# A change to a kernel

A Trainium2 kernel in Tile for eight cores. Each change is traced through the code before it is run; then its result is given, and at the end why.

## The reference

~~~python
import jax, jax.numpy as jnp
from jax import lax
import numpy as np
D_MODEL = 1024
BATCH = 1
SEQ = 1024
DEPTH = 1
CHUNK = 64
LEFT_CHUNKS = 8
BAND = (LEFT_CHUNKS + 1) * CHUNK
ATT_HEADS = 8
ATT_HEAD_DIM = 64
ATT_WIDTH = ATT_HEADS * ATT_HEAD_DIM
MAX_REL = 128
LRU_WIDTH = D_MODEL
LRU_BLOCKS = 16
LRU_BLOCK = LRU_WIDTH // LRU_BLOCKS
CONV_WIDTH = 4
LRU_C = 8.0
D_FF = 2816
N_SUB = 3
EPS = 1e-6
PROJ_SIZES = (ATT_WIDTH, ATT_WIDTH, ATT_WIDTH, LRU_WIDTH, LRU_WIDTH, D_MODEL, D_MODEL)
PROJ_WIDTH = sum(PROJ_SIZES)
kernel_name = "hybrid_chunked_attn_rglru_macaron_block"
def rmsnorm(x, g):
    xf = x.astype(jnp.float32)
    y = xf * lax.rsqrt(jnp.mean(xf * xf, axis=-1, keepdims=True) + EPS)
    return (y * g.astype(jnp.float32)).astype(x.dtype)
def modulate(h, shift, scale):
    return h * (1 + scale[:, None, :]) + shift[:, None, :]
def swiglu(h, w_gu, w_down):
    g, u = jnp.split(h @ w_gu, 2, axis=-1)
    return (jax.nn.silu(g) * u) @ w_down
def chunked_attention(q, k, v, rel_bias):
    b, s, _ = q.shape
    nc = s // CHUNK
    q = q.reshape(b, nc, CHUNK, ATT_HEADS, ATT_HEAD_DIM)
    k = k.reshape(b, nc, CHUNK, ATT_HEADS, ATT_HEAD_DIM)
    v = v.reshape(b, nc, CHUNK, ATT_HEADS, ATT_HEAD_DIM)
    pad = ((0, 0), (LEFT_CHUNKS, 0), (0, 0), (0, 0), (0, 0))
    kp, vp = jnp.pad(k, pad), jnp.pad(v, pad)
    kb = jnp.concatenate([kp[:, j:j + nc] for j in range(LEFT_CHUNKS + 1)], axis=2)
    vb = jnp.concatenate([vp[:, j:j + nc] for j in range(LEFT_CHUNKS + 1)], axis=2)
    scores = jnp.einsum('bnqhd,bnkhd->bhnqk', q, kb).astype(jnp.float32) * (ATT_HEAD_DIM ** -0.5)
    qi = jnp.arange(CHUNK)[:, None]
    kj = jnp.arange(BAND)[None, :]
    rel = jnp.clip(qi - kj + LEFT_CHUNKS * CHUNK, -MAX_REL, MAX_REL) + MAX_REL
    bias = rel_bias.astype(jnp.float32)[:, rel]
    scores = scores + bias[None, :, None, :, :]
    valid = (jnp.arange(nc)[:, None] - LEFT_CHUNKS + jnp.arange(BAND)[None, :] // CHUNK) >= 0
    scores = jnp.where(valid[None, None, :, None, :], scores, jnp.finfo(jnp.float32).min)
    p = jax.nn.softmax(scores, axis=-1).astype(v.dtype)
    out = jnp.einsum('bhnqk,bnkhd->bnqhd', p, vb)
    return out.reshape(b, s, ATT_WIDTH)
def causal_depthwise_conv(x, w, bias):
    rhs = w[:, None, :]
    y = lax.conv_general_dilated(x, rhs, window_strides=(1,), padding=[(CONV_WIDTH - 1, 0)],
                                 dimension_numbers=('NWC', 'WIO', 'NWC'),
                                 feature_group_count=x.shape[-1])
    return y + bias
def block_diag_linear(x, w, bias):
    b, s, _ = x.shape
    xb = x.reshape(b, s, LRU_BLOCKS, LRU_BLOCK)
    return jnp.einsum('bsnk,nkj->bsnj', xb, w).reshape(b, s, LRU_WIDTH) + bias
def rg_lru(x, w_a, b_a, w_x, b_x, lam):
    r = jax.nn.sigmoid(block_diag_linear(x, w_a, b_a).astype(jnp.float32))
    i = jax.nn.sigmoid(block_diag_linear(x, w_x, b_x).astype(jnp.float32))
    log_a = -LRU_C * r * jax.nn.softplus(-lam.astype(jnp.float32))
    a = jnp.exp(log_a)
    mult = jnp.sqrt(-jnp.expm1(2.0 * log_a))
    u = mult * (i * x.astype(jnp.float32))
    def combine(left, right):
        a1, b1 = left
        a2, b2 = right
        return a1 * a2, a2 * b1 + b2
    _, h = lax.associative_scan(combine, (a, u), axis=1)
    return h.astype(x.dtype)
def mixer(h, w_in, rel_bias, conv_w, conv_b, lru_wa, lru_ba, lru_wx, lru_bx, lru_lambda,
          w_att_o, w_rec_o, w_out):
    proj = h @ w_in
    idx = [int(v) for v in np.cumsum(PROJ_SIZES)[:-1]]
    q, k, v, xr, yr, g_att, g_rec = jnp.split(proj, idx, axis=-1)
    att = chunked_attention(q, k, v, rel_bias) @ w_att_o
    xr = causal_depthwise_conv(xr, conv_w, conv_b)
    rec = (rg_lru(xr, lru_wa, lru_ba, lru_wx, lru_bx, lru_lambda) * jax.nn.gelu(yr)) @ w_rec_o
    merged = jax.nn.sigmoid(g_att) * att + jax.nn.sigmoid(g_rec) * rec
    return merged @ w_out
def sandwich(x, fn, g_pre, g_post, shift, scale, gate, res_w):
    h = modulate(rmsnorm(x, g_pre), shift, scale)
    y = rmsnorm(fn(h), g_post)
    return x + res_w * gate[:, None, :] * y
def setup_float32(seed: int = 0) -> dict:
    key = jax.random.key(0)
    ks = jax.random.split(key, 24)
    L, D, F, W = DEPTH, D_MODEL, D_FF, LRU_WIDTH
    nrm = lambda k, shape, fan_in: jax.random.normal(k, shape, jnp.float32) * (fan_in ** -0.5)
    u = jax.random.uniform(ks[20], (L, W), jnp.float32, 0.9, 0.999)
    p = u ** (1.0 / LRU_C)
    lam = jnp.log(p) - jnp.log1p(-p)
    return {
        "x": jax.random.normal(ks[0], (BATCH, SEQ, D), jnp.float32),
        "c": jax.random.normal(ks[1], (BATCH, D), jnp.float32),
        "w_ada": nrm(ks[2], (L, D, N_SUB * 3 * D), D) * 0.5,
        "b_ada": 0.02 * jax.random.normal(ks[3], (L, N_SUB * 3 * D), jnp.float32),
        "norm_pre": 1.0 + 0.05 * jax.random.normal(ks[4], (L, N_SUB, D), jnp.float32),
        "norm_post": 1.0 + 0.05 * jax.random.normal(ks[5], (L, N_SUB, D), jnp.float32),
        "ffn1_w_gu": nrm(ks[6], (L, D, 2 * F), D),
        "ffn1_w_down": nrm(ks[7], (L, F, D), F),
        "w_in": nrm(ks[8], (L, D, PROJ_WIDTH), D),
        "rel_bias": 0.5 * jax.random.normal(ks[9], (L, ATT_HEADS, 2 * MAX_REL + 1), jnp.float32),
        "conv_w": nrm(ks[10], (L, CONV_WIDTH, W), CONV_WIDTH),
        "conv_b": 0.02 * jax.random.normal(ks[11], (L, W), jnp.float32),
        "lru_wa": nrm(ks[12], (L, LRU_BLOCKS, LRU_BLOCK, LRU_BLOCK), LRU_BLOCK),
        "lru_ba": 0.02 * jax.random.normal(ks[13], (L, W), jnp.float32),
        "lru_wx": nrm(ks[14], (L, LRU_BLOCKS, LRU_BLOCK, LRU_BLOCK), LRU_BLOCK),
        "lru_bx": 0.02 * jax.random.normal(ks[15], (L, W), jnp.float32),
        "lru_lambda": lam,
        "w_att_o": nrm(ks[16], (L, ATT_WIDTH, D), ATT_WIDTH),
        "w_rec_o": nrm(ks[17], (L, W, D), W),
        "w_out": nrm(ks[18], (L, D, D), D),
        "ffn2_w_gu": nrm(ks[19], (L, D, 2 * F), D),
        "ffn2_w_down": nrm(ks[21], (L, F, D), F),
    }
def reference_float32(x, c, w_ada, b_ada, norm_pre, norm_post, ffn1_w_gu, ffn1_w_down, w_in, rel_bias,
              conv_w, conv_b, lru_wa, lru_ba, lru_wx, lru_bx, lru_lambda, w_att_o, w_rec_o,
              w_out, ffn2_w_gu, ffn2_w_down):
    b = x.shape[0]
    c_act = jax.nn.silu(c)
    for l in range(DEPTH):
        mod = (c_act @ w_ada[l] + b_ada[l]).reshape(b, N_SUB, 3, D_MODEL)
        ffn1 = lambda h: swiglu(h, ffn1_w_gu[l], ffn1_w_down[l])
        mix = lambda h: mixer(h, w_in[l], rel_bias[l], conv_w[l], conv_b[l], lru_wa[l], lru_ba[l],
                              lru_wx[l], lru_bx[l], lru_lambda[l], w_att_o[l], w_rec_o[l], w_out[l])
        ffn2 = lambda h: swiglu(h, ffn2_w_gu[l], ffn2_w_down[l])
        x = sandwich(x, ffn1, norm_pre[l, 0], norm_post[l, 0], mod[:, 0, 0], mod[:, 0, 1], mod[:, 0, 2], 0.5)
        x = sandwich(x, mix, norm_pre[l, 1], norm_post[l, 1], mod[:, 1, 0], mod[:, 1, 1], mod[:, 1, 2], 1.0)
        x = sandwich(x, ffn2, norm_pre[l, 2], norm_post[l, 2], mod[:, 2, 0], mod[:, 2, 1], mod[:, 2, 2], 0.5)
    return x
_drawn_inputs = setup_float32
def setup_float32(seed=0):
    import zlib
    import numpy as np
    out = dict(_drawn_inputs(seed))
    spreads = {}
    factors = {'norm_post': 3.156, 'rel_bias': 3.193, 'conv_b': 3.043, 'lru_ba': 26.935, 'lru_bx': 8.0}
    for name, (base, spread) in spreads.items():
        noise = np.random.default_rng([zlib.crc32(name.encode()), seed]).standard_normal(out[name].shape)
        drawn = base * np.exp(spread * noise) if base else spread * noise
        out[name] = __import__('jax').numpy.asarray(drawn.astype(out[name].dtype))
    for name, factor in factors.items():
        out[name] = (out[name] * factor).astype(out[name].dtype)
    return out
def setup_inputs():
    return {k: jnp.asarray(v).astype(jnp.bfloat16) for k, v in setup_float32(0).items()}
def reference(**inputs):
    out = reference_float32(**{k: v.astype(jnp.float32) for k, v in inputs.items()})
    return jax.tree.map(lambda v: v.astype(jnp.bfloat16), out)
~~~

## The kernel

This version passes the check below. Parts that the changes do not touch are left out, as marked.

~~~python
import concourse.bass as bass
from concourse import mybir
BF = mybir.dt.bfloat16
F32 = mybir.dt.float32
ACTF = mybir.ActivationFunctionType
ALU = mybir.AluOpType
AX = mybir.AxisListType
EIGHT = ("core_a", "core_b", "hbm")
D = 1024
DFF = 2816
FL = DFF // 8
EPS = 1e-6
# ... lines 13 to 24 left out
        "lru_bx": (None, EIGHT),
        "lru_lambda": (None, EIGHT),
    }
def kernel(tc, ins, outs):
    nc = tc.nc
    out = outs[0]
    GROUP = [list(range(8))]
    pid = nc.sync.partition_id()
    from contextlib import ExitStack
    with ExitStack() as es:
        P = lambda name, bufs=1, **k: es.enter_context(tc.sbuf_pool(name=name, bufs=bufs, **k))
        dst = P("dst")
        cst = P("cst")
        wts = P("wts")
        reg = P("reg")
        work = P("work", 2)
        psum = es.enter_context(tc.psum_pool(name="mm", bufs=4))
        psum2 = es.enter_context(tc.psum_pool(name="mm2", bufs=2))
        es.enter_context(tc.manual_schedule(engines={mybir.EngineType.PE}))
        hta = dst.tile([128, 8, 8, 128], BF, name="hta")
        htb = dst.tile([128, 8, 8, 128], BF, name="htb")
        ract = dst.tile([128, 22, 128], BF, name="ract")
        rrec = dst.tile([128, 8, 128], BF, name="rrec")
        rg = dst.tile([128, 8, 256], BF, name="rg")
        ratt = dst.tile([128, 4, 128], BF, name="ratt")
        rmod0 = dst.tile([128, 8, 16], F32, name="rmod0")
        rmod1 = dst.tile([128, 8, 56], F32, name="rmod1")
        def after(dma, *insts):
# ... lines 53 to 58 stand in the diff
        nc.scalar.dma_start(out=ccol[:], in_=ins["c"][0].rearrange("(p o) -> p o", o=1))
        rb = cst.tile([1, 257], BF, name="rb")
        rflip = cst.tile([128, 2], BF, name="rflip")
        ada = wts.tile([128, 9216], BF, name="ada", tag="A")
        nc.sync.dma_start(out=ada[:, 0:2048], in_=ins["w_ada"][0][:, 0:2048])
        vrow = cst.tile([128, 128], BF, name="vrow")
        nc.scalar.dma_start(out=vrow[0:72, :], in_=ins["b_ada"][0].rearrange("(j p) -> j p", p=128))
        nc.scalar.dma_start(out=vrow[72:96, :], in_=ins["norm_pre"][0].rearrange("s (j p) -> (s j) p", p=128))
        def load_gu(name):
            g = wts.tile([128, 8, FL], BF, name=name + "g", tag="wg")
# ... lines 69 to 83 stand in the diff
        winb = wts.tile([128, 8, 320], BF, name="winb")
        win = ins["w_in"][0]
        def load_win(dst_ap, base, n):
            d = nc.sync.dma_start(out=dst_ap, in_=win[:, bass.ds(pid * n + base, n)].rearrange("(k p) f -> p k f", p=128))
            after(d, lastac)
        def load_mixer():
            load_win(wina[:, :, 128:256], 1536, 128)
            load_win(wina[:, :, 0:64], 0, 64)
            load_win(wina[:, :, 64:128], 512, 64)
            load_win(wina[:, :, 256:384], 2560, 128)
            load_win(winb[:, :, 0:64], 1024, 64)
            load_win(winb[:, :, 64:192], 3584, 128)
            load_win(winb[:, :, 192:320], 4608, 128)
        ident = cst.tile([128, 128], BF, name="ident")
        anti = cst.tile([128, 128], BF, name="anti")
        halfi = cst.tile([128, 128], BF, name="halfi")
        ones = cst.tile([128, 128], BF, name="ones")
        nhalf = cst.tile([128, 1], F32, name="nhalf")
        warm = cst.tile([128, 1], F32, name="warm")
        nc.vector.memset(nhalf[:], -0.5)
        nc.scalar.activation(out=warm[:], in_=nhalf[:], func=ACTF.Silu)
        nc.vector.memset(ident[:], 0.0)
        nc.vector.memset(ones[:], 1.0)
        nc.vector.memset(anti[:], 0.0)
        nc.vector.memset(halfi[:], 0.0)
        for t, v, pat, base in ((ident, 1.0, -1, 0), (anti, 1.0, 1, -127), (halfi, 0.5, -1, 0)):
            nc.gpsimd.affine_select(out=t[:], in_=t[:], compare_op=ALU.not_equal, fill=v, base=base,
                                    pattern=[[pat, 128]], channel_multiplier=1)
# ... lines 112 to 114 left out
        def load_small():
            nc.sync.dma_start(out=rflip[:], in_=ins["rel_bias"][0, 0, 0:256].rearrange("(a p) -> p a", p=128))
            nc.sync.dma_start(out=rb[:], in_=ins["rel_bias"][0])
            nc.sync.dma_start(out=vrow2[0:4, :], in_=ins["conv_w"][0])
            for i, n in enumerate(["conv_b", "lru_ba", "lru_bx", "lru_lambda"]):
                nc.sync.dma_start(out=vrow2[4 + i:5 + i, :], in_=ins[n][:, :])
            nc.gpsimd.memset(wab[:], 0.0)
            nc.gpsimd.memset(wxb[:], 0.0)
            for b in range(2):
                s = slice(64 * b, 64 * b + 64)
                nc.sync.dma_start(out=wab[s, s], in_=ins["lru_wa"][0, b])
                nc.sync.dma_start(out=wxb[s, s], in_=ins["lru_wx"][0, b])
        def position_bias():
# ... lines 128 to 135 left out
            hankel = bass.AP(tensor=rdram, offset=0, ap=[[1, 128], [1, 640]])
            nc.sync.dma_start(out=bh[:], in_=hankel)
        es.enter_context(tc.collective(
            replica_groups=GROUP,
            shared_outs=[hta[:], htb[:], ract[:], rrec[:], rg[:], ratt[:], rmod0[:], rmod1[:]],
# ... lines 141 to 144 left out
        def send(dst_ap, src_ap, acq, **kw):
            s = next(semi)
            inc = cc.remote_dma_broadcast_einops(dst_ap, src_ap, remote_sem=s, **kw)
            cc.wait_inc(s, inc, acquire=[acq])
        def rsqrt(ms):
            r = work.tile([128, 1], F32, name="rstd")
            nc.gpsimd.tensor_tensor(out=r[:], in0=ms, in1=nhalf[:], op=ALU.pow)
            return r
        PIECES = (0, 1, 2, 3)
        def keep_warm(n):
            pw = psum2.tile([128, 512], F32, name="pw", tag="ps")
            for i in range(n):
                nc.tensor.matmul(pw[:], lhsT=ident[:], rhs=xb0[:, 0:512], start=True, stop=True)
        def transposes(srcs, scl, shf, hsrc, ht):
            last = []
            for n, j in enumerate(PIECES):
                pt = psum.tile([128, 2, 128], F32, name="ptn", tag="mm")
                for k in range(2):
                    kk = 2 * j + k
                    for i, (xs, dg) in enumerate(srcs):
                        nc.tensor.matmul(pt[:, k, :], lhsT=xs[:, kk * 128:(kk + 1) * 128], rhs=dg[:], start=(i == 0), stop=(i == len(srcs) - 1))
                if scl is None:
                    eng = nc.scalar.copy if n % 2 else nc.vector.tensor_copy
                    last.append(eng(out=hsrc[:, 2 * j:2 * j + 2, :], in_=pt[:]))
                else:
                    for k in range(2):
# ... lines 171 to 173 left out
                        if n % 2:
                            last.append(nc.scalar.activation(out=o, in_=pt[:, k, :], func=ACTF.Identity, scale=sc, bias=sf))
                        else:
                            last.append(nc.vector.tensor_scalar(out=o, in0=pt[:, k, :], scalar1=sc, scalar2=sf, op0=ALU.mult, op1=ALU.add))
                dv = ht[:, :, 2 * j:2 * j + 2, :]
                send(dv.rearrange("p r k t -> p r (k t)"), hsrc[:, 2 * j:2 * j + 2, :].rearrange("p k t -> p (k t)"), dv,
                     repeat="R p f -> S p R f")
            return last
        cact = cst.tile([128, 1], BF, name="cact")
        nc.scalar.activation(out=cact[:], in_=ccol[:], func=ACTF.Silu)
        hs0 = work.tile([128, 8, 128], BF, name="hs", tag="hs", bufs=1)
        junk = work.tile([128, 1024], BF, name="junk", tag="junk", bufs=1)
        ss0 = cst.tile([128, 1], F32, name="ss0")
        nc.scalar.activation(out=junk[:], in_=xb0[:], func=ACTF.Square, accum_out=ss0[:])
        sxx = cst.tile([128, 1], F32, name="sxx0")
        nc.vector.tensor_scalar(out=sxx[:], in0=ss0[:], scalar1=1.0 / D, scalar2=EPS, op0=ALU.mult, op1=ALU.add)
        r0 = rsqrt(sxx[:])
        dg0 = work.tile([128, 128], BF, name="dgn")
        nc.vector.tensor_scalar_mul(out=dg0[:], in0=ident[:], scalar1=r0[:])
        def ada_piece(j0, j1, rm):
            n = j1 - j0
            pm = psum.tile([128, n], F32, name="pm", tag="mm")
            for j in range(n):
                nc.tensor.matmul(pm[:, j:j + 1], lhsT=ada[:, (j0 + j) * 128:(j0 + j + 1) * 128], rhs=cact[:], start=True, stop=True)
            sm = cst.tile([128, n], F32, name=f"sm{j0}")
            cp = nc.vector.tensor_copy(out=sm[:], in_=pm[:])
            send(rm[:], sm[:], rm[:], repeat="R p f -> S p R f")
# ... lines 201 to 206 stand in the diff
        def bulk1():
            d = nc.sync.dma_start(out=ada[:, 2048:9216], in_=ins["w_ada"][0][:, 2048:9216])
            after(d, *arrived)
            load_small()
            return load_down("ffn1_w_down", *arrived)
        wreco = wts.tile([128, 8, 1024], BF, name="wreco")
        watto = wts.tile([128, 4, 1024], BF, name="watto")
        pvec = psum.tile([128, 128], F32, name="pvec", tag="mm")
        nc.tensor.matmul(pvec[:, 0:120], lhsT=vrow[0:120, :], rhs=ident[0:120, 0:120], start=True, stop=True)
        vec = cst.tile([128, 128], F32, name="vec")
        nc.vector.tensor_copy(out=vec[:, 0:120], in_=pvec[:, 0:120])
        def mod_finish(j0, j1, rm):
            nc.vector.tensor_reduce(out=mod[:, j0:j1], in_=rm[:].rearrange("p r j -> p j r"), axis=AX.X, op=ALU.add)
            nc.vector.tensor_add(out=mod[:, j0:j1], in0=mod[:, j0:j1], in1=vec[:, j0:j1])
        scl = [scl0] + [cst.tile([128, 8], F32, name=f"scl{s}") for s in (1, 2)]
        gcol = [cst.tile([128, 8], F32, name=f"gcol{s}") for s in range(3)]
        grow = [cst.tile([128, 1024], BF, name=f"grow{s}") for s in range(3)]
        shf = [mod[:, 24 * s:24 * s + 8] for s in range(3)]
        def mk_scl(s):
            nc.vector.scalar_tensor_tensor(out=scl[s][:], in0=mod[:, 24 * s + 8:24 * s + 16], scalar=1.0,
                                           in1=vec[:, 72 + 8 * s:80 + 8 * s], op0=ALU.add, op1=ALU.mult)
        def mk_gate(s):
            nc.vector.scalar_tensor_tensor(out=gcol[s][:], in0=mod[:, 24 * s + 16:24 * s + 24], scalar=(0.5, 1.0, 0.5)[s],
                                           in1=vec[:, 96 + 8 * s:104 + 8 * s], op0=ALU.mult, op1=ALU.mult)
            dgg = work.tile([128, 8, 128], BF, name="dgg", tag="junk", bufs=1)
            nc.vector.tensor_tensor(out=dgg[:], in0=ident[:].unsqueeze(1).to_broadcast([128, 8, 128]),
                                    in1=gcol[s][:].unsqueeze(2).to_broadcast([128, 8, 128]), op=ALU.mult)
            pb = psum2.tile([128, 1024], F32, name="pb", tag="ps")
            for h in range(2):
                nc.tensor.matmul(pb[:, h * 512:(h + 1) * 512], lhsT=ones[:], rhs=dgg[:, 4 * h:4 * h + 4, :], start=True, stop=True)
            nc.scalar.copy(out=grow[s][:], in_=pb[:])
        mod_finish(0, 16, rmod0)
        mk_scl(0)
        for k in range(8):
                v = hta[:, :, k, :]
                i = nc.vector.tensor_scalar(out=v, in0=v, scalar1=scl[0][:, k:k + 1], scalar2=shf[0][:, k:k + 1], op0=ALU.mult, op1=ALU.add)
                if k == 0:
                    arrived.append(i)
        wd1 = bulk1()
        dcw = cst.tile([128, 4, 128], BF, name="dcw")
        hba = cst.tile([128, 2], F32, name="hba")
        sp = cst.tile([128, 1], F32, name="sp")
        ch = cst.tile([128, 1], F32, name="ch")
        nch = cst.tile([128, 1], F32, name="nch")
        def lru_vectors():
            pvec = psum.tile([128, 128], F32, name="pvec", tag="mm")
            nc.tensor.matmul(pvec[:, 0:8], lhsT=vrow2[:], rhs=ident[0:8, 0:8], start=True, stop=True)
            nc.vector.tensor_copy(out=vec[:, 120:128], in_=pvec[:, 0:8])
            for j in range(4):
                nc.vector.tensor_scalar_mul(out=dcw[:, j, :], in0=ident[:], scalar1=vec[:, 120 + j:121 + j])
# ... lines 257 to 265 stand in the diff
                m = (t1 - t0) * 16
# ... lines 267 to 277 stand in the diff
                    nc.scalar.activation(out=sg[0:m, :], in_=pg[h][0:m, :], func=ACTF.Silu)
                    la = nc.vector.tensor_tensor(out=ac[0:m, h * 512:(h + 1) * 512], in0=pu[0:m, h, :], in1=sg[0:m, :], op=ALU.mult)
                dv = ract[:, t0:t1, :]
                send(dv, ac[0:m].rearrange("p (s f) -> p s f", s=8), dv, rearrange="R (t q) S f -> S (R q) t f", sizes=dict(q=16))
            return la
        def ffn_down(wd, hook=None):
            py = [psum.tile([128, 512], F32, name="py", tag="mm") for _ in range(2)]
            for i, (t0, t1, h) in enumerate(((0, 8, 0), (8, 16, 0), (0, 16, 1), (16, 22, 0), (16, 22, 1))):
                for t in range(t0, t1):
                    nc.tensor.matmul(py[h][:], lhsT=ract[:, t, :], rhs=wd[:, t, h * 512:(h + 1) * 512], start=(t == 0), stop=(t == 21))
                if hook is not None:
                    hook(i)
            return py
        def norm_chain(py, s, x_f, x_b, sxx, xname, final=False):
            ssy = work.tile([128, 2], F32, name="ssy", bufs=1)
            syy = work.tile([128, 2], F32, name="syy", bufs=1)
            sxy = work.tile([128, 2], F32, name="sxy", bufs=1)
            yg = work.tile([128, 1024], BF, name="yg", bufs=1)
            sy0 = work.tile([128, 1], F32, name="sy0", bufs=1)
            hcs = [slice(h * 512, (h + 1) * 512) for h in range(2)]
            def sq_y(h):
                junk = work.tile([128, 512], BF, name="junka", tag="junka")
                nc.scalar.activation(out=junk[:], in_=py[h][:], func=ACTF.Square, accum_out=ssy[:, h:h + 1])
            def gated(h):
                return nc.vector.tensor_tensor(out=yg[:, hcs[h]], in0=py[h][:], in1=grow[s][:, hcs[h]], op=ALU.mult)
            def cross(h):
                junk = work.tile([128, 512], BF, name="junkv", tag="junkv")
                nc.vector.scalar_tensor_tensor(out=junk[:], in0=yg[:, hcs[h]], scalar=2.0 / D, in1=x_b[:, hcs[h]],
                                               op0=ALU.mult, op1=ALU.mult, accum_out=sxy[:, h:h + 1])
            def sq_yg(h):
                junk = work.tile([128, 512], BF, name="junka", tag="junka")
                nc.scalar.activation(out=junk[:], in_=yg[:, hcs[h]], func=ACTF.Square, accum_out=syy[:, h:h + 1])
# ... lines 310 to 315 left out
                for h in range(2):
                    cross(h)
                    sq_yg(h)
            ms = work.tile([128, 1], F32, name="ms")
            nc.vector.tensor_scalar(out=ms[:], in0=ssy[:, 1:2], scalar1=sy0[:], scalar2=1.0 / D, op0=ALU.add, op1=ALU.mult)
            r = rsqrt(ms[:])
            if final:
                x3 = work.tile([128, 1024], BF, name=xname, tag="junk", bufs=1)
                for h in range(2):
                    hc = slice(h * 512, (h + 1) * 512)
                    nc.vector.scalar_tensor_tensor(out=x3[:, hc], in0=yg[:, hc], scalar=r[:], in1=x_f[:, hc], op0=ALU.mult, op1=ALU.add)
                return x3
            s2 = work.tile([128, 2], F32, name="s2", bufs=1)
            nc.vector.tensor_scalar(out=s2[:, 0:1], in0=syy[:, 0:1], scalar1=syy[:, 1:2], scalar2=1.0 / D, op0=ALU.add, op1=ALU.mult)
            nc.vector.tensor_add(out=s2[:, 1:2], in0=sxy[:, 0:1], in1=sxy[:, 1:2])
            t1 = work.tile([128, 1], F32, name="t1", bufs=1)
            nc.vector.tensor_scalar(out=t1[:], in0=s2[:, 0:1], scalar1=r[:], scalar2=s2[:, 1:2], op0=ALU.mult, op1=ALU.add)
            sxn = cst.tile([128, 1], F32, name="sx" + xname)
            nc.vector.tensor_scalar(out=sxn[:], in0=t1[:], scalar1=r[:], scalar2=sxx[:], op0=ALU.mult, op1=ALU.add)
            r2 = rsqrt(sxn[:])
            dga = work.tile([128, 128], BF, name="dgna")
            dgb = work.tile([128, 128], BF, name="dgnb")
            nc.vector.tensor_scalar(out=dga[:], in0=ident[:], scalar1=r[:], scalar2=r2[:], op0=ALU.mult, op1=ALU.mult)
            nc.vector.tensor_scalar_mul(out=dgb[:], in0=ident[:], scalar1=r2[:])
            return yg, r, [(yg, dga), (x_b, dgb)], sxn
        def mod_rest():
            ada_piece(16, 72, rmod1)
# ... lines 343 to 351 stand in the diff
        mk_scl(1)
        mk_scl(2)
        py1 = ffn_down(wd1, gates)
        wout = wts.tile([128, 8, 1024], BF, name="wout", tag="A")
        yg1, rr1, srcs, sxx1 = norm_chain(py1, 0, xb0, xb0, sxx, "x1")
        keep_warm(14)
        hs1 = work.tile([128, 8, 128], BF, name="hs", tag="hs", bufs=1)
        last1 = transposes(srcs, scl[1], shf[1], hs1, htb)
        x1 = cst.tile([128, 1024], F32, name="x1")
        after(nc.scalar.activation(out=warm[:], in_=nhalf[:], func=ACTF.Gelu_apprx_tanh), *last1)
        i = nc.vector.scalar_tensor_tensor(out=x1[:], in0=yg1[:], scalar=rr1[:], in1=xb0[:], op0=ALU.mult, op1=ALU.add)
# ... lines 363 to 369 stand in the diff
            after(i, *last1)
        for r, c in ((slice(64, 128), slice(576, 640)), (slice(0, 64), slice(0, 64))):
            after(nc.vector.memset(bh[r, c], NEG), *last1)
        off = [0]
        def rt(shape, dt, name, nbuf=1):
            sz = 1
            for v in shape[1:]:
                sz *= v
            sz *= 4 if dt == F32 else 2
            sz = -(-sz // 32) * 32
            t = [reg.tile(shape, dt, name=f"{name}{i}", offset=off[0] + i * sz) for i in range(nbuf)]
            off[0] += sz * nbuf
            assert off[0] <= 22 * 2048, off[0]
            return t[0] if nbuf == 1 else t
        xrp = rt([128, 1028], BF, "xrp")
# ... lines 385 to 391 stand in the diff
        gy = rt([128, 1024], BF, "gy")
        rec = rt([128, 1024], BF, "rec")
        qk = rt([128, 1024], BF, "qk")
        kp = rt([128, 1024], BF, "kp")
        vv = rt([128, 8, 128], BF, "vv")
        gs = rt([128, 8, 256], BF, "gs")
        ats = rt([64, 8, 128], BF, "ats")
        pe = rt([128, 640], BF, "pe", 2)
        pT = rt([128, 5, 128], BF, "pT", 2)
        after(nc.vector.memset(xrp[:, 0:4], 0.0), *last1)
        after(nc.vector.memset(kp[64:128, :], 0.0), *last1)
        after(nc.vector.memset(vv[:, :, 64:128], 0.0), *last1)
        keep_warm(8)
        pxr = [psum.tile([128, 512], F32, name="pxr", tag="mm") for _ in range(2)]
        pqk = [psum.tile([128, 512], F32, name="pqk", tag="mm") for _ in range(2)]
        pyr = psum2.tile([128, 2, 512], F32, name="pyr", tag="ps")
        for k in range(8):
# ... lines 409 to 417 stand in the diff
            nc.vector.tensor_copy(out=kp[0:64, hs], in_=pqk[h][64:128, :])
        nc.scalar.activation(out=gy[:], in_=pyr[:].rearrange("p h f -> p (h f)"), func=ACTF.Gelu_apprx_tanh)
        def vproj(R):
            pv = psum.tile([128, 320], F32, name="pv", tag="mm")
# ... lines 422 to 428 stand in the diff
            nk = nb * 128
            j0 = (b0 - (R - 4)) * 128
            ps = psum2.tile([128, 640], F32, name="ps", tag="ps")
            for a, b in ((0, min(nk, 512)), (512, nk)):
                if b <= a:
                    continue
                nc.tensor.matmul(ps[:, a:b], lhsT=qk[:, R * 128:(R + 1) * 128], rhs=kp[:, b0 * 128 + a:b0 * 128 + b], start=True, stop=False)
                nc.tensor.matmul(ps[:, a:b], lhsT=anti[:], rhs=bh[:, j0 + a:j0 + b], start=False, stop=True)
# ... lines 437 to 448 stand in the diff
                if b <= a:
                    continue
                ptp = psum.tile([128, 4, 128], F32, name="ptp", tag="mm")
                for kb in range(a, b):
                    nc.tensor.matmul(ptp[:, kb - a, :], lhsT=pe[R % 2][:, kb * 128:(kb + 1) * 128], rhs=dg[:], start=True, stop=True)
                if a == 0:
                    nc.scalar.copy(out=pT[R % 2][:, a:b, :], in_=ptp[:, 0:b - a, :])
                else:
                    nc.vector.tensor_copy(out=pT[R % 2][:, a:b, :], in_=ptp[:, 0:b - a, :])
        def pvmul(R):
            b0, nb = span(R)
            po = psum.tile([128, 128], F32, name="po", tag="mm")
            for kb in range(nb):
                nc.tensor.matmul(po[:], lhsT=vv[:, b0 + kb, :], rhs=pT[R % 2][:, kb, :], start=(kb == 0), stop=(kb == nb - 1))
            nc.vector.tensor_copy(out=ats[:, R, :], in_=po[0:64, :])
        vproj(0)
        for h in range(2):
            pc = psum.tile([128, 512], F32, name="pc", tag="mm")
# ... lines 467 to 501 stand in the diff
        send(ratt[:], ats[:], ratt[:], rearrange="R (t q) S f -> S (R q) t f", sizes=dict(q=16))
        nc.scalar.activation(out=warm[:], in_=su7[:], func=ACTF.Silu)
        prec = psum2.tile([128, 2, 512], F32, name="prec", tag="ps")
        m12 = [work.tile([128, 1024], BF, name=f"m{i}", bufs=1) for i in range(2)]
        for h in range(2):
            for k in range(8):
                nc.tensor.matmul(prec[:, h, :], lhsT=rrec[:, k, :], rhs=wreco[:, k, h * 512:(h + 1) * 512], start=(k == 0), stop=(k == 7))
        g4 = lambda ap: ap.rearrange("p (r f) -> p r f", r=4)
        for h in range(2):
            nc.vector.scalar_tensor_tensor(out=g4(m12[0][:, h * 512:(h + 1) * 512]), in0=rg[:, 4 * h:4 * h + 4, 128:256], scalar=1.0,
                                           in1=g4(prec[:, h, :]), op0=ALU.add, op1=ALU.mult)
        mgT = work.tile([128, 8, 128], BF, name="mgT", bufs=1)
        for h in range(2):
            pa = psum.tile([128, 512], F32, name="pa", tag="mm")
            for t in range(4):
                nc.tensor.matmul(pa[:], lhsT=ratt[:, t, :], rhs=watto[:, t, h * 512:(h + 1) * 512], start=(t == 0), stop=(t == 3))
            nc.vector.scalar_tensor_tensor(out=g4(m12[1][:, h * 512:(h + 1) * 512]), in0=rg[:, 4 * h:4 * h + 4, 0:128], scalar=1.0,
                                           in1=g4(pa[:]), op0=ALU.add, op1=ALU.mult)
        for h in range(2):
            pt = psum.tile([128, 4, 128], F32, name="ptm", tag="mm")
            for k in range(4):
                kk = 4 * h + k
                for i in range(2):
                    nc.tensor.matmul(pt[:, k, :], lhsT=m12[i][:, kk * 128:(kk + 1) * 128], rhs=halfi[:], start=(i == 0), stop=(i == 1))
            nc.vector.tensor_copy(out=mgT[:, 4 * h:4 * h + 2, :], in_=pt[:, 0:2, :])
            nc.scalar.copy(out=mgT[:, 4 * h + 2:4 * h + 4, :], in_=pt[:, 2:4, :])
        py2 = [psum.tile([128, 512], F32, name="py2", tag="mm") for _ in range(2)]
        for k0, h in ((0, 0), (0, 1), (4, 0), (4, 1)):
            for k in range(k0, k0 + 4):
                nc.tensor.matmul(py2[h][:], lhsT=mgT[:, k, :], rhs=wout[:, k, h * 512:(h + 1) * 512], start=(k == 0), stop=(k == 7))
        yg2, rr2, srcs, sxx2 = norm_chain(py2, 1, x1, x1b, sxx1, "x2")
        keep_warm(14)
        hs2 = work.tile([128, 8, 128], BF, name="hs", tag="hs", bufs=1)
        last2 = transposes(srcs, scl[2], shf[2], hs2, hta)
        x2 = cst.tile([128, 1024], F32, name="x2")
# ... lines 537 to 543 stand in the diff
        for h in range(2):
            o3 = htb[:, 4 * h:4 * h + 4].rearrange("p r k t -> p (r k t)").rearrange("p (r f) -> p r f", r=8)
            send(o3, x3[:, h * 512:(h + 1) * 512], o3, repeat="R p f -> S p R f")
            nc.sync.dma_start(out=ov[:, :, h * 512:(h + 1) * 512], in_=o3)
~~~

## The check

Each version is built for the chip and then run in the instruction-level simulator with its race detector on. The run must end, and the outputs must be finite and agree with the reference within bounds. A version can fail by a data race, a semaphore race, a deadlock, NaN or inf, wrong values, a read of memory that it has not written, or a refusal by the build. The simulator fills memory that was never written with NaN and refuses most reads of bytes that still belong to an earlier tile. Tile gives a tile its slot at its first write; tiles of one tag take their slots in the order in which the code first writes them, while other ready work may be reordered; a deadlock over slots is found when the kernel is built. The race detector takes semaphore waits and drains, with what follows from them, as order. Queue order serves between TensorE's matmuls and transposes, except in the row-tile case below; on another engine it does not order a compute instruction's write after an earlier compute instruction's read, whatever the distance. It also counts as data races, when nothing orders them, two engines on one PSUM bank and 32-partition quadrant, reads included; two matmuls from different row tiles of one tiling mode into one bank and quadrant; and two Pool instructions in which different Q7 cores both read or both write the same 16 partitions, the cores being counted from each operand's start partition. A wait on an engine's compute instruction covers its earlier compute instructions. Most reads of SBUF or PSUM bytes last written under another tensor's name are refused, padding included.

## Change 1, to the kernel above

~~~diff
--- before.py
+++ after.py
@@ -53,6 +53,10 @@
             for i in insts:
                 tc.add_manual_dep(dma.ins, i.ins.name, mybir.DependencyInfo(mybir.DependencyClass.Sync, mybir.DependencyReason.DATA),
                                   reason="load behind the exchange")
+        def behind(inst, prev):
+            tc.add_manual_dep(inst.ins, prev.ins.name, mybir.DependencyInfo(mybir.DependencyClass.NoSync, mybir.DependencyReason.DATA),
+                              reason="issue order")
+            return inst
         xb0 = cst.tile([128, 1024], BF, name="xb0")
         nc.sync.dma_start(out=xb0[:], in_=ins["x"][0])
         ccol = cst.tile([128, 1], BF, name="ccol")
@@ -69,15 +73,15 @@
             u = wts.tile([128, 8, FL], BF, name=name + "u", tag="wu")
             src = ins[name][0]
             d = nc.sync.dma_start(out=g[:], in_=src[:, bass.ds(pid * FL, FL)].rearrange("(k p) f -> p k f", p=128))
-            d2 = nc.sync.dma_start(out=u[:], in_=src[:, bass.ds(pid * FL + DFF, FL)].rearrange("(k p) f -> p k f", p=128))
-            return g, u, (d, d2)
+            second = lambda: nc.sync.dma_start(out=u[:], in_=src[:, bass.ds(pid * FL + DFF, FL)].rearrange("(k p) f -> p k f", p=128))
+            return g, u, d, second
         def load_down(name, *behind):
             t = reg.tile([128, 22, 1024], BF, name=name, offset=0)
             src = ins[name][0].rearrange("(R t q) d -> t R q d", t=22, q=16)
             for a in range(22):
                 after(nc.sync.dma_start(out=t[:, a, :], in_=src[a]), *behind)
             return t
-        wg1, wu1, _ = load_gu("ffn1_w_gu")
+        wg1, wu1, _, load_u1 = load_gu("ffn1_w_gu")
         nc.scalar.dma_start(out=vrow[96:120, :], in_=ins["norm_post"][0].rearrange("s (j p) -> (s j) p", p=128))
         vrow2 = cst.tile([8, 128], BF, name="vrow2")
         wina = wts.tile([128, 8, 384], BF, name="wina")
@@ -201,6 +205,7 @@
             return cp
         smc = ada_piece(0, 16, rmod0)
         last0 = transposes([(xb0, dg0)], None, None, hs0, hta)
+        after(load_u1(), *last0)
         mod = cst.tile([128, 72], F32, name="mod")
         scl0 = cst.tile([128, 8], F32, name="scl0")
         arrived = []
@@ -257,9 +262,9 @@
             nc.vector.tensor_scalar_mul(out=hba[:], in0=vec[:, 125:127], scalar1=0.5)
             nc.scalar.activation(out=sp[:], in_=vec[:, 127:128], func=ACTF.Softplus, scale=-1.0)
             nc.vector.tensor_scalar_mul(out=ch[:], in0=sp[:], scalar1=-4.0)
-            nc.vector.tensor_scalar_mul(out=nch[:], in0=sp[:], scalar1=4.0)
+            nc.vector.tensor_scalar_mul(out=nch[:], in0=sp[:], scalar1=2.0)
         TS = ((0, 8), (8, 16), (16, 22))
-        def ffn_up(ht, wg, wu, hook=None):
+        def ffn_up(ht, wg, wu, hook=None, g_first=False):
             for i, (t0, t1) in enumerate(TS):
                 if i == 2 and hook is not None:
                     hook()
@@ -267,11 +272,16 @@
                 cs = slice(t0 * 16, t1 * 16)
                 pg = [psum.tile([128, 512], F32, name="pg", tag="mm") for _ in range(2)]
                 pu = psum2.tile([128, 2, 512], F32, name="pu", tag="ps")
-                for k in range(8):
-                    for h in range(2):
-                        nc.tensor.matmul(pg[h][0:m, :], lhsT=wg[:, k, cs], rhs=ht[:, 4 * h:4 * h + 4, k, :], start=(k == 0), stop=(k == 7))
-                    for h in range(2):
-                        nc.tensor.matmul(pu[0:m, h, :], lhsT=wu[:, k, cs], rhs=ht[:, 4 * h:4 * h + 4, k, :], start=(k == 0), stop=(k == 7))
+                gm = lambda k: [nc.tensor.matmul(pg[h][0:m, :], lhsT=wg[:, k, cs], rhs=ht[:, 4 * h:4 * h + 4, k, :], start=(k == 0), stop=(k == 7)) for h in range(2)]
+                um = lambda k: [nc.tensor.matmul(pu[0:m, h, :], lhsT=wu[:, k, cs], rhs=ht[:, 4 * h:4 * h + 4, k, :], start=(k == 0), stop=(k == 7)) for h in range(2)]
+                if i == 0 and g_first:
+                    for f in (gm, um):
+                        for k in range(8):
+                            f(k)
+                else:
+                    for k in range(8):
+                        gm(k)
+                        um(k)
                 ac = work.tile([128, 1024], BF, name="ac")
                 for h in range(2):
                     sg = work.tile([128, 512], BF, name="sg")
@@ -343,9 +353,9 @@
             lru_vectors()
             position_bias()
         def gates(i):
-            if i < 3:
-                mk_gate(i)
-        lastac = ffn_up(hta, wg1, wu1, mod_rest)
+            if i in (1, 2):
+                mk_gate(i - 1)
+        lastac = ffn_up(hta, wg1, wu1, mod_rest, g_first=True)
         load_mixer()
         after(nc.sync.dma_start(out=watto[:], in_=ins["w_att_o"][0].rearrange("(p t) d -> p t d", t=4)), lastac)
         mod_finish(16, 72, rmod1)
@@ -363,7 +373,8 @@
         after(i, *last1)
         x1b = work.tile([128, 1024], BF, name="xbf", bufs=1)
         nc.vector.tensor_copy(out=x1b[:], in_=x1[:])
-        wg2, wu2, d = load_gu("ffn2_w_gu")
+        wg2, wu2, d, load_u2 = load_gu("ffn2_w_gu")
+        d = (d, load_u2())
         d = (nc.sync.dma_start(out=wreco[:], in_=ins["w_rec_o"][0].rearrange("(k p) d -> p k d", p=128)),) + d + (
             nc.sync.dma_start(out=wout[:], in_=ins["w_out"][0].rearrange("(k p) d -> p k d", p=128)),)
         for i in d:
@@ -385,7 +396,6 @@
         xc = rt([128, 1024], BF, "xc")
         tr = rt([128, 1024], F32, "tr")
         aa = rt([128, 1024], F32, "aa")
-        th = rt([128, 1024], BF, "th")
         ti = rt([128, 1024], BF, "ti")
         sq = rt([128, 1024], BF, "sq")
         bb = rt([128, 1024], BF, "bb")
@@ -409,9 +419,8 @@
             for lo, pp in ((128, (pxr[0][:], pxr[1][:])), (0, (pqk[0][:], pqk[1][:])), (256, (pyr[:, 0, :], pyr[:, 1, :]))):
                 for h in range(2):
                     nc.tensor.matmul(pp[h], lhsT=wina[:, k, lo:lo + 128], rhs=htb[:, 4 * h:4 * h + 4, k, :], start=(k == 0), stop=(k == 7))
-        for h in range(2):
-            hs = slice(h * 512, (h + 1) * 512)
-            nc.vector.tensor_copy(out=xrp[:, 4 + h * 512:516 + h * 512], in_=pxr[h][:])
+        nc.vector.tensor_copy(out=xrp[:, 4:516], in_=pxr[0][:])
+        nc.scalar.copy(out=xrp[:, 516:1028], in_=pxr[1][:])
         for h in range(2):
             hs = slice(h * 512, (h + 1) * 512)
             nc.scalar.activation(out=qk[:, hs], in_=pqk[h][:], func=ACTF.Copy, scale=0.125)
@@ -422,7 +431,7 @@
             for k in range(8):
                 nc.tensor.matmul(pv[:], lhsT=htb[:, R, k, :], rhs=winb[:, k, :], start=(k == 0), stop=(k == 7))
             nc.vector.tensor_copy(out=vv[:, R, 0:64], in_=pv[:, 0:64].rearrange("p (q t) -> p t q", t=4))
-            nc.scalar.activation(out=gs[:, R, :], in_=pv[:, 64:320], func=ACTF.Tanh, scale=0.5)
+            return nc.scalar.activation(out=gs[:, R, :], in_=pv[:, 64:320], func=ACTF.Tanh, scale=0.5)
         span = lambda R: (max(0, R - 4), R + 1 - max(0, R - 4))
         def scores(R):
             b0, nb = span(R)
@@ -437,12 +446,12 @@
             nm = work.tile([128, 1], F32, name="nm")
             nc.vector.reduce_max(out=nm[:], in_=ps[:, 0:nk], axis=AX.X, negate=True)
             su = work.tile([128, 1], F32, name="su")
-            nc.scalar.activation(out=pe[R % 2][:, 0:nk], in_=ps[:, 0:nk], func=ACTF.Exp, bias=nm[:], accum_out=su[:])
+            ex = nc.scalar.activation(out=pe[R % 2][:, 0:nk], in_=ps[:, 0:nk], func=ACTF.Exp, bias=nm[:], accum_out=su[:])
             ri = work.tile([128, 1], F32, name="ri")
             nc.vector.reciprocal(out=ri[:], in_=su[:])
             dg = work.tile([128, 128], BF, name="dga")
             nc.vector.tensor_scalar_mul(out=dg[:], in0=ident[:], scalar1=ri[:])
-            return dg, su
+            return dg, su, ex
         def ptrans(R, dg):
             b0, nb = span(R)
             for a, b in ((0, min(nb, 4)), (4, nb)):
@@ -467,35 +476,48 @@
             for j in range(4):
                 nc.tensor.matmul(pc[:], lhsT=dcw[:, j, :], rhs=xrp[:, h * 512 + 1 + j:h * 512 + 513 + j], start=(j == 0), stop=(j == 3))
             nc.vector.tensor_scalar_add(out=xc[:, h * 512:(h + 1) * 512], in0=pc[:], scalar1=vec[:, 124:125])
-        vproj(1)
+        dgs = {}
+        dgs[0], _, ex0 = scores(0)
+        t1 = vproj(1)
+        last = []
         for h in range(2):
             hs = slice(h * 512, (h + 1) * 512)
             for w, o, b in ((wab, tr, 0), (wxb, ti, 1)):
                 pr = psum.tile([128, 512], F32, name="pr", tag="mm")
                 nc.tensor.matmul(pr[:], lhsT=w[:], rhs=xc[:, hs], start=True, stop=True)
-                nc.scalar.activation(out=o[:, hs], in_=pr[:], func=ACTF.Tanh, scale=0.5, bias=hba[:, b:b + 1])
-        dgs = {0: scores(0)[0]}
-        nc.scalar.activation(out=th[:], in_=tr[:], func=ACTF.Tanh, scale=nch[:], bias=nch[:])
-        nc.scalar.activation(out=aa[:], in_=tr[:], func=ACTF.Exp, scale=ch[:], bias=ch[:])
-        nc.vector.scalar_tensor_tensor(out=xc[:], in0=ti[:], scalar=1.0, in1=xc[:], op0=ALU.add, op1=ALU.mult)
-        nc.gpsimd.tensor_tensor(out=tr[:], in0=aa[:], in1=aa[:], op=ALU.mult)
-        nc.vector.scalar_tensor_tensor(out=tr[:], in0=tr[:], scalar=1.0, in1=th[:], op0=ALU.add, op1=ALU.mult)
-        nc.scalar.activation(out=sq[:], in_=tr[:], func=ACTF.Sqrt, scale=0.25)
-        nc.gpsimd.tensor_tensor(out=bb[:], in0=sq[:], in1=xc[:], op=ALU.mult)
+                behind(nc.scalar.activation(out=o[:, hs], in_=pr[:], func=ACTF.Tanh, scale=0.5, bias=hba[:, b:b + 1]), t1)
+        dgs[1], _, ex1 = scores(1)
         for h in range(2):
             hs = slice(h * 512, (h + 1) * 512)
-            nc.vector.tensor_tensor_scan(out=tr[:, hs], data0=aa[:, hs], data1=bb[:, hs], initial=tr[:, 511:512] if h else 0.0, op0=ALU.mult, op1=ALU.add)
-            nc.gpsimd.tensor_tensor(out=rec[:, hs], in0=tr[:, hs], in1=gy[:, hs], op=ALU.mult)
-        send(rrec[:], rec[:].rearrange("p (s f) -> p s f", s=8), rrec[:], rearrange="R p S f -> S p R f")
-        prec = None
+            nc.scalar.activation(out=aa[:, hs], in_=tr[:, hs], func=ACTF.Tanh, scale=nch[:], bias=nch[:])
+        root = nc.scalar.activation(out=sq[:], in_=aa[:], func=ACTF.Sqrt)
+        pre = nc.scalar.activation(out=warm[:], in_=nhalf[:], func=ACTF.Exp)
+        for i in (pre, ex0, ex1):
+            behind(i, root)
+        for R in (2, 3, 4):
+            behind(vproj(R), pre)
+        for h in range(2):
+            hs = slice(h * 512, (h + 1) * 512)
+            nc.vector.scalar_tensor_tensor(out=xc[:, hs], in0=ti[:, hs], scalar=1.0, in1=xc[:, hs], op0=ALU.add, op1=ALU.mult)
+            nc.vector.tensor_scalar_add(out=tr[:, hs], in0=aa[:, hs], scalar1=1.0)
+            nc.vector.reciprocal(out=tr[:, hs], in_=tr[:, hs])
+            nc.vector.tensor_scalar(out=aa[:, hs], in0=tr[:, hs], scalar1=2.0, scalar2=-1.0, op0=ALU.mult, op1=ALU.add)
+            nc.gpsimd.tensor_tensor(out=xc[:, hs], in0=xc[:, hs], in1=sq[:, hs], op=ALU.mult)
+            nc.gpsimd.tensor_tensor(out=bb[:, hs], in0=tr[:, hs], in1=xc[:, hs], op=ALU.mult)
         for R in range(8):
-            if R + 1 < 8:
-                dgs[R + 1], su7 = scores(R + 1)
+            ptrans(R, dgs[R])
             if R + 2 < 8:
-                vproj(R + 2)
-                if R + 2 == 7:
-                    send(rg[:], gs[:], rg[:], rearrange="R p S f -> S p R f")
-            ptrans(R, dgs[R])
+                dgs[R + 2], su7, _ = scores(R + 2)
+            if R < 2:
+                hs = slice(R * 512, (R + 1) * 512)
+                nc.vector.tensor_tensor_scan(out=tr[:, hs], data0=aa[:, hs], data1=bb[:, hs], initial=tr[:, 511:512] if R else 0.0, op0=ALU.mult, op1=ALU.add)
+                nc.gpsimd.tensor_tensor(out=rec[:, hs], in0=tr[:, hs], in1=gy[:, hs], op=ALU.mult)
+            if R == 2:
+                send(rrec[:], rec[:].rearrange("p (s f) -> p s f", s=8), rrec[:], rearrange="R p S f -> S p R f")
+            if R + 5 < 8:
+                vproj(R + 5)
+            if R == 3:
+                send(rg[:], gs[:], rg[:], rearrange="R p S f -> S p R f")
             if R >= 1:
                 pvmul(R - 1)
         pvmul(7)
@@ -537,7 +559,7 @@
         after(nc.vector.scalar_tensor_tensor(out=x2[:], in0=yg2[:], scalar=rr2[:], in1=x1[:], op0=ALU.mult, op1=ALU.add), *last2)
         wd2 = load_down("ffn2_w_down", *last2)
         keep_warm(7)
-        ffn_up(hta, wg2, wu2)
+        ffn_up(hta, wg2, wu2, lambda: mk_gate(2))
         py3 = ffn_down(wd2)
         x3 = norm_chain(py3, 2, x2, None, None, "x3", final=True)
         ov = out[0].rearrange("(r p) d -> p r d", p=128)
~~~

### Trace

1. Hunks in order.
 - `behind(inst, prev)` is a new helper adding a NoSync edge.
 - `load_gu` returns the second load as a lambda. `load_u1` is called after the first `transposes`, behind `last0`.
 - `nch` becomes 2·sp instead of 4·sp.
 - `ffn_up` gains `g_first`, which reorders the `pg` and `pu` matmuls for i=0.
 - `gates` calls mk_gate(0) and mk_gate(1) at hook indices 1 and 2. mk_gate(2) moves to the second `ffn_up` (tags "junk" and "ps").
 - `d` for wg2/wu2 is rebuilt as a tuple.
 - `th` is removed from `reg`.
 - The second half of `xrp` is evacuated by ScalarE.
 - `vproj` returns its Tanh, and `scores` also returns its Exp.
 - The recurrence algebra and the attention loop are reordered: `scores` runs two ahead, `vproj` five ahead, and the scans sit at R=0 and R=1.

2. Names. The first call unpacks `wg1, wu1, _, load_u1`, four values from four. The second unpacks `wg2, wu2, d, load_u2`, then `d = (d, load_u2())` is a tuple, so the concatenation holds. `load_down(name, *behind)` shadows the helper only inside itself, where `after(..., *behind)` uses the parameter. All three values of `scores` are taken at each call. `prec = None` goes, and `prec` is assigned by `psum2.tile` before use.

3. `wu1` timing. Who writes it before `um` reads it? `after(load_u1(), *last0)` is traced before `ffn_up(hta, wg1, wu1, ...)`, so the read depends on the DMA. Can the SP queue block itself? `last0` are the copies into `hs0`; they need xb0, `dg0` and PE work, and xb0's load was issued earlier. No cycle forms.

4. `g_first`. For i=0, `gm(0..7)` runs and then `um(0..7)`. pg[0] and pg[1] are one bank each, and pu[:,0] and pu[:,1] are one bank each. Each bank gets start at k=0 and stop at k=7. The Trainium skill (PSUM) says `first_mm` clears only its own bank, so no group loses its bits. The lambdas capture `pg`, `pu`, `cs` and are called in the same iteration.

5. Gates. `ffn_down` calls hook(0..4), and i=1,2 give mk_gate(0) and mk_gate(1). grow[0] is then written before `norm_chain(py1, 0, ...)` and grow[1] before `norm_chain(py2, 1, ...)`. grow[2] is first read in `norm_chain(py3, 2, ...)`, after `ffn_up(hta, wg2, wu2, lambda: mk_gate(2))`. In that call "ps" goes pu(0), pu(1), pb, pu(2). pb takes pu(0)'s slot once its `ac` multiply has read it, and pu(2) takes pu(1)'s. The "junk" tag has one buffer: dgg(2) is read by two matmuls, then `x3` follows. No circular hold.

6. Is the algebra right? With r=(1+tr)/2, log_a = −4·sp·(1+tr). The new aa is T = tanh(2·sp·(1+tr)) = tanh(−log_a/2). Then a = (1−T)/(1+T) = 2/(1+T) − 1, which matches `scalar1=2.0, scalar2=-1.0` on tr=1/(1+T). Next, 1−a² = 4T/(1+T)², so mult = 2·sqrt(T)/(1+T). With i=(1+ti)/2, u = sqrt(T)·(1+ti)·xc/(1+T). The code forms xc=(ti+1)·xc, xc·sq, then tr·xc: the same value, with no 0.25 needed. T is not negative, since tr ≥ −1 and nch > 0, so Sqrt is safe and 1+T is at least 1. sp is about 1e-4 to 1.3e-2, so 2/(1+T)−1 in fp32 errs by about 1e-7, small against 1−a. bf16 in `sq`, `xc` and `bb` is the rounding class used before.

7. In-place order. `root` reads all of `aa` (T), and only later does DVE overwrite aa[:, hs] with a. `tr` is read by the Tanh to aa, then rewritten with 1+T and its reciprocal. GpSimd reads tr for bb, and scan R=0 writes tr[:,0:512] after that. These are accesses that Tile tracks, on different engines and on the same one. `xc` is overwritten by DVE after the `pr` matmuls read it, also tracked. The Pool pair xc→bb covers the same partitions from 0, so each Q7 core reads its own writes. Scan R=1 takes `tr[:, 511:512]` from scan R=0.

8. Does `th`'s removal leave a hole? Later `rt` offsets move down 2048 bytes together and `off[0]` shrinks. No reader of `th` remains.

9. Forward edges: can `behind(ex0, root)` close a cycle? ex0 is traced before root. Root's ancestors are the two Tanh to aa, the two `pr` Tanh that write `tr`, their `pr` matmuls, xc, and t1 through `behind(..., t1)`. PE keeps its order: scores(0) matmuls, vproj(1), four pr, scores(1). None of these reads pe, su or dg from ex0. ps tiles: pyr, ps(0), ps(1); ps(1) waits for the Gelu on pyr, not for ex0. mm tiles: pv(1) is freed by its vv copy and t1, and each pr by its own Tanh. Root is therefore reachable without ex0 or ex1. ex1 depends on root, and root does not need scores(1). All edges join ScalarE instructions, so NoSync suffices. Whether the builder accepts an edge to a later-traced instruction does not show in the printed lines; the graph itself is acyclic.

10. vproj(2..4) Tanh sit behind `pre`, and pre behind root. Three pv tiles occupy mm slots until then. The next PE needs are ptrans(0)'s ptp in the fourth slot, with input from ex0, also behind root. Root needs nothing later on PE.

11. The loop.
 - R=0: ptrans(0), scores(2) into pe[0] and the dg slot of dgs[0], both just read; then scan, vproj(5).
 - R=1: ptrans(1), scores(3), scan, vproj(6), pvmul(0) from pT[0].
 - R=2: ptrans(2) writes pT[0] after pvmul(0) read it; scores(4); send rrec, both halves of rec written; vproj(7); pvmul(1).
 - R=3: send rg, gs 0..7 all written.
 - R=5: scores(7) gives su7. R=6, 7: no scores. pvmul(7) follows.
 Two dg and two su tiles are live at most, against bufs=2. The rrec, rg, ratt send order is as before, so `semi` hands out the same semaphores. Each vv block is written before its pvmul.

12. `xrp`: DVE writes 4:516 from pxr[0] and ScalarE writes 516:1028 from pxr[1]. The banks differ, and the columns are disjoint and complete. The conv at h=1 reads 513..1027, dependent on both.

13. Cross-core reuse. Second writes into hta and htb still follow receipt of peers' later sends, and vproj(7)'s reads of htb precede that core's rg send. Nothing is moved past its send.

14. Weighing. No fault is found. The riskiest change is the backward-pointing `behind(i, root)` for ex0 and ex1 together with two live ps tiles; it is closed by `root` needing only `aa`, whose producers precede scores(1) on PE. The forecast is a pass, with residual risk in how the scheduler treats a forward edge.

Verdict before the run: it passes the check (chance of passing: 84 in 100).

### Result

The version passed the check.

## Why change 1 passed

A near version gave wrong values:

~~~text
AssertionError: relative error 1.297074e-01 > 2e-2
assert 0.1297074132931786 < 0.02
~~~

From that version to this one:

~~~diff
--- before.py
+++ after.py
@@ -263,5 +263,5 @@
             nc.scalar.activation(out=sp[:], in_=vec[:, 127:128], func=ACTF.Softplus, scale=-1.0)
             nc.vector.tensor_scalar_mul(out=ch[:], in0=sp[:], scalar1=-4.0)
-            nc.vector.tensor_scalar_mul(out=nch[:], in0=sp[:], scalar1=4.0)
+            nc.vector.tensor_scalar_mul(out=nch[:], in0=sp[:], scalar1=2.0)
         TS = ((0, 8), (8, 16), (16, 22))
         def ffn_up(ht, wg, wu, hook=None, g_first=False):
~~~

The easiest place to break is the constant in `nch`, whose meaning changes with the new recurrence. The reference gives log_a = −8·r·softplus(−lam). With r = (1+tr)/2 and `sp` as the softplus, log_a = −4·sp·(1+tr).

The old code used `nch` = 4·sp for tanh(−log_a), beside a separate `Exp` for a. The new code takes both quantities from one T written to `aa`: `sq` is sqrt(T), and `scalar1=2.0, scalar2=-1.0` on 1/(1+T) gives (1−T)/(1+T). That equals exp(log_a) only when T = tanh(−log_a/2) = tanh(2·sp·(1+tr)). Hence `scalar1=2.0` in the `nch` line. The input factor is then sqrt(1−a²) = 2·sqrt(T)/(1+T), whose 2 cancels the half in i = (1+ti)/2.

The near version kept `scalar1=4.0` and differs in nothing else. Its T is tanh(−log_a), so (1−T)/(1+T) is exp(2·log_a), the square of the right decay, and the input factor is sqrt(1−a⁴). All values stay finite, and nothing is misordered, so only the comparison catches it: `relative error 1.297074e-01 > 2e-2`.

The deciding rule is this identity, read from the code and the reference; no page of the Trainium skill is needed.

On a chip. No chip run of this version is shown, and a pass in the simulator leaves that open.

The trace in hindsight. The forecast was right. Step 6 decided it: it derives log_a = −4·sp·(1+tr), takes T at half of −log_a, and carries both a and the input factor through. Its range for sp also recounts: −ln(u)/8 for u from 0.9 to 0.999 is about 1.3e-2 down to 1.25e-4. Step 9 left open whether the builder takes `behind(ex0, root)`, where ex0 is traced first; the pass settles that it does, with no deadlock over slots. Step 13 rests on the unprinted collective set-up. Step 14 ranked the edges as the riskiest change, while the near version's fault sits in the `nch` constant that step 6 had closed.

To carry over. When a change derives a decay and its input factor from a new shared intermediate, re-derive every constant that feeds it from the reference, since a scale kept from the old formula gives finite, well-ordered, wrong values.
